# A change to a kernel

A Trainium2 kernel in Tile. Each change is traced through the code before it is run; then its result is given, and at the end why.

## The inputs

From the reference program:

~~~python
D_MODEL = 1024
BATCH = 1
SEQ = 512
DEPTH = 2
GRID_W = 64
CTX_LEN = 256
HEAD_DIM = 64
N_HEADS_A = 8
N_KV_A = 2
N_HEADS_B = 8
N_KV_B = 2
BRANCH_WIDTH = 512
CONV_K = 3
WINDOW = 128
Q_BLOCK = 128
N_BRANCH = 3
N_EXPERTS = 16
EXPERT_HIDDEN = 1024
CAPACITY_FACTOR = 2
ROPE_BASE = 10000.0
EPS = 1e-6
NEG_INF = -1e30
KV_A = N_KV_A * HEAD_DIM
KV_B = N_KV_B * HEAD_DIM
KV_END = 2 * KV_A + 2 * KV_B
OFF_QA = KV_END
OFF_QB = OFF_QA + N_HEADS_A * HEAD_DIM
OFF_CONV = OFF_QB + N_HEADS_B * HEAD_DIM
OFF_GATE = OFF_CONV + 3 * BRANCH_WIDTH
PROJ_WIDTH = OFF_GATE + N_BRANCH * D_MODEL
DEPTH_2 = 1
A_HEAD_DIM = 64
A_HEADS_PER_GROUP = 4
A_GROUPS = ((128, 1), (512, 4), (2048, 16))
A_HEADS = A_HEADS_PER_GROUP * len(A_GROUPS)
A_WIDTH = A_HEADS * A_HEAD_DIM
A_OUT = A_HEADS_PER_GROUP * A_HEAD_DIM
A_ROT_DIM = A_HEAD_DIM // 4
A_ROPE_THETA = 500000.0
B_HEADS = 8
B_NOPE = 64
B_ROPE = 32
B_QK = B_NOPE + B_ROPE
B_V = 64
B_Q_RANK = 512
B_KV_RANK = 256
B_ROPE_THETA = 10000.0
def setup_inputs(seed=0):
    out = dict(first_inputs(seed))
    for name, value in second_inputs(seed + 1).items():
        if name != "x":
            out[name + "_2"] = value
    return out
def setup_inputs(seed=0):
    import zlib
    import numpy as np
    out = dict(_drawn_inputs(seed))
    spreads = {}
    factors = {'g_mix': 3.532,
     'g_ffn': 4.627,
     'qg_a': 8.0,
     'kg_a': 8.0,
     'qg_b': 8.0,
     'kg_b': 8.0,
     'sink_b': 8.0,
     'b_gate_2': 64.0,
     'mla_q_norm_2': 22.68,
     'norm_mix_pre_2': 6.072,
     'mla_kv_norm_2': 8.0,
     'w_o_a_2': 3.127,
     'norm_mix_post_2': 8.0,
     'norm_mlp_pre_2': 8.0,
     'norm_mlp_post_2': 21.702}
    for name, (base, spread) in spreads.items():
        noise = np.random.default_rng([zlib.crc32(name.encode()), seed]).standard_normal(out[name].shape)
        drawn = base * np.exp(spread * noise) if base else spread * noise
        out[name] = __import__('jax').numpy.asarray(drawn.astype(out[name].dtype))
    for name, factor in factors.items():
        out[name] = (out[name] * factor).astype(out[name].dtype)
    return out
~~~

## The kernel

This version passes the check below. Parts that the changes do not touch are left out, as marked.

~~~python
import itertools
from contextlib import ExitStack
import numpy as np
import concourse.bass as bass
import concourse.tile as tile
from concourse import mybir
F32 = mybir.dt.float32
F32R = mybir.dt.float32r
BF16 = mybir.dt.bfloat16
U32 = mybir.dt.uint32
AF = mybir.ActivationFunctionType
ALU = mybir.AluOpType
AX = mybir.AxisListType.X
PSUM = bass.MemoryType.PSUM
# ... lines 15 to 18 left out
TC = 256
NE = 16
EPS = 1e-6
MASKED = -(2.0 ** 100)
def shape_constants():
# ... lines 24 to 41 left out
    row, col = (n // 64).astype(f), (n % 64).astype(f)
# ... lines 43 to 60 left out
class Kernel:
    def __init__(self, tc, ins, out):
        self.tc, self.nc, self.A, self.out = tc, tc.nc, ins, out
        self.background, self.later = [], []
        self.ticks, self.period, self.r, self.gain = 0, 1, {}, {}
        self.nprob, self.pin = 4, False
        self.route, self.aff = {}, {}
    def mm3(self, ps, wh, wl, xh, xl, first, last, skip=False):
        mm = self.nc.tensor.matmul
        mm(ps, wh, xh, start=first, stop=False, skip_group_check=skip)
        mm(ps, wh, xl, start=False, stop=False, skip_group_check=skip)
        mm(ps, wl, xh, start=False, stop=last, skip_group_check=skip)
    def weights(self, parts, n=1024):
# ... lines 74 to 76 left out
        raw = wp.tile([128, 1024], F32, name="raw", tag="raw", bufs=nraw)
# ... lines 78 to 96 left out
    def fm(self, W, nk, c0, ncol, xh, xl, T, consume, heads=False, arriving=False):
# ... lines 98 to 118 left out
        ps = [self.pd.tile([128, 512], F32, name="d", tag="d") for _ in range(min(n, self.nd))]
        return ps + [self.po.tile([128, 512], F32, name="o", tag="o") for _ in range(n - len(ps))]
    def tm(self, W, nk, c0, ncol, xh, xl, T, consume, arriving=False, pairs=False):
        nt = T // 128
        per = 1024 // ncol
        chunks = [(ch, min(per, nk - ch)) for ch in range(0, nk, per)]
        def product(t, ps, ch, ck, h, l, only=None):
# ... lines 126 to 129 left out
        if arriving:
            ws = [self.load_w(W, ch, ck, c0, ncol) for ch, ck in chunks]
            yield
            S = self.ps.tile([128, 1024], F32, name="S", tag="S")
# ... lines 134 to 142 left out
        elif len(chunks) <= 2:
            ws = [self.load_w(W, ch, ck, c0, ncol) for ch, ck in chunks]
# ... lines 145 to 212 left out
        ps = self.pt.tile([128, 512], F32, name="rps", tag="t")
# ... lines 214 to 233 left out
        ps = self.pt.tile([128, 512], F32, name="nps", tag="t")
# ... lines 235 to 242 left out
    def norm_split(self, x, nk, T, A, B, h, l, r=None, rows=None):
# ... lines 244 to 255 left out
    def gained(self, x, A, h, l, strided=False):
# ... lines 257 to 264 left out
    def column_rstd(self, x, r):
# ... lines 266 to 275 left out
        ps = self.pt.tile([128, 512], F32, name="nps", tag="t")
        n = r.shape[1] * r.shape[2]
        self.fold(ps, acc, slice(0, n))
        self.rstd(r.rearrange("p a t -> p (a t)"), ps[:, :n], x.shape[1] * 128)
    def column(self, acc, r):
        ps = self.pt.tile([128, 512], F32, name="nps", tag="t")
        self.fold(ps, acc, slice(0, 4))
        self.rstd(r, ps[:, :4], D)
    def fold(self, ps, acc, columns=slice(0, 8)):
        accs = acc if isinstance(acc, list) else [acc]
        for i in range(columns.start, columns.stop):
            for m, acc in enumerate(accs):
                a = acc[:, i * 128:i * 128 + 128] if i < 4 else acc[:, i - 4::4]
                self.nc.tensor.matmul(ps[:, i:i + 1], a, self.ones[:, 0:1], start=m == 0, stop=m == len(accs) - 1)
    def rows_to_cols(self, rows, n, name):
        nc = self.nc
        ps = self.pd.tile([128, 512], F32, name="cps", tag="d")
        nc.tensor.transpose(ps[:, :n], rows[:n, :], self.ident[:n, :n])
# ... lines 294 to 296 left out
    def constants(self):
        nc, A, cp = self.nc, self.A, self.cp
        self.ident = cp.tile([128, 128], F32, name="ident")
        nc.sync.dma_start(self.ident, A["k_ident"])
        self.rows = cp.tile([128, 2, NE], F32, name="rows")
        nc.gpsimd.dma_start(self.rows, A["k_rows"])
        self.identr = cp.tile([128, 128], F32R, name="identr")
        nc.vector.tensor_copy(self.identr, self.ident)
        self.identb = cp.tile([128, 128], BF16, name="identb")
        nc.vector.tensor_copy(self.identb, self.ident)
# ... lines 307 to 319 left out
    def load_layer_vectors(self, l):
        nc, A = self.nc, self.A
        rows = self.tp.tile([128, 512], F32, name="rows", tag="hn", bufs=4)[:, :128]
        def ld(r0, ap, n):
            nc.scalar.dma_start(rows[r0:r0 + n, :], ap)
# ... lines 325 to 334 left out
        return self.rows_to_cols(rows, n, f"vec{l}")
    def load_vectors_2(self):
        nc, A = self.nc, self.A
        rows = self.tp.tile([128, 512], F32, name="rows2", tag="tmp", bufs=5)[:, :128]
        n = 0
        for nm in ("norm_mix_pre_2", "b_gate_2", "mla_q_norm_2", "mla_kv_norm_2", "norm_mix_post_2",
                   "norm_mlp_pre_2", "norm_mlp_post_2"):
            r = A[nm].shape[0] // 128
            nc.scalar.dma_start(rows[n:n + r, :], A[nm].rearrange("(r p) -> r p", p=128))
            n += r
        vec = self.vec2 = self.rows_to_cols(rows, n, "vec2")
        self.hb = self.cp.tile([128, 16], F32, name="hb")
        nc.vector.tensor_scalar(self.hb, vec[:, 8:24], 0.5, None, ALU.mult)
        yield
    def silu_cond(self, vec):
        nc = self.nc
        cs = self.cs = self.cp.tile([128, 8, 2], F32, name="cs")
        for i in range(2):
            nc.scalar.activation(cs[:, :, i], vec[:, 76 + 8 * i:84 + 8 * i], AF.Silu)
        cst = self.cp.tile([128, 8, 4], F32R, name="cst")
        nc.scalar.activation(cst[:, :, 0:2], cs, AF.Copy)
        nc.vector.tensor_sub(cst[:, :, 2:4], cs, cst[:, :, 0:2])
        self.cst = cst
    def step(self):
        for g in list(self.background):
            if next(g, self) is self:
                self.background.remove(g)
            else:
                break
    def alternate(self, *gens):
        live = list(gens)
        while live:
            live = [g for g in live if next(g, self) is not self]
    def drain(self):
        while self.background:
            self.step()
    def ada(self, l, pieces):
        nc = self.nc
        W = self.A["w_ada"][l]
        vec, mod = self.vec[l], self.mod[l]
        for p in pieces:
            s = self.tp.tile([128, 32], F32, name="asum", tag="asum", bufs=2)
            for q in range(4):
                ps = self.pd.tile([128, 512], F32, name="d", tag="d")[:4, :256]
                for ch in range(0, 8, 4):
                    h, lo = self.load_w(W, ch, 4, p * 1024 + q * 256, 256)
                    for k in range(4):
                        st = self.cst[:, ch + k, :]
                        nc.tensor.matmul(ps, st, h[:, k, :], start=ch + k == 0, stop=False)
                        nc.tensor.matmul(ps, st, lo[:, k, :], start=False, stop=ch + k == 7)
                rows = self.tp.tile([4, 256], F32, name="arow", tag="arow", bufs=1)
                nc.scalar.activation(rows, ps, AF.Copy)
                pt = self.pt.tile([128, 512], F32, name="apt", tag="t")
                for j in range(2):
                    nc.tensor.transpose(pt[:, j * 4:j * 4 + 4], rows[:, j * 128:j * 128 + 128], self.ident[:4, :4])
                nc.vector.tensor_copy(s[:, q * 8:q * 8 + 8], pt[:, :8])
                if q < 3:
                    yield
            s4 = s.rearrange("p (j r) -> p j r", r=4)
            for i in range(2):
                m = mod[:, i, p * 8:p * 8 + 8]
                nc.vector.tensor_add(m, s4[:, :, i], s4[:, :, 2 + i])
                nc.vector.tensor_add(m, m, vec[:, p * 8:p * 8 + 8])
                if p in (1, 4):
                    g = vec[:, 48:56] if p == 1 else vec[:, 56:64]
                    nc.vector.tensor_scalar(m, m, 1.0, None, ALU.add)
                    nc.vector.tensor_mul(m, m, g)
            yield
    def first_ada(self, raw):
        nc = self.nc
# ... lines 405 to 432 stand in the diff
        nc = self.nc
        nt = T // 128
        ss = self.r[T] = self.cp.tile([128, 8], F32, name=f"r{T}", tag=f"r{T}")
        for t in range(nt):
            nc.sync.dma_start(tok[:, t], src[t * 128:t * 128 + 128, :])
        yield
        for t in range(nt):
            xt = tok[:, t]
            for hf in range(2):
                ps = self.pd.tile([128, 512], F32, name="xps", tag="d")
                for j in range(4):
                    k = hf * 4 + j
                    nc.tensor.transpose(ps[:, j * 128:j * 128 + 128], xt[:, k * 128:k * 128 + 128], self.ident)
# ... lines 446 to 454 left out
    def head_gain(self, l, nm, lat):
# ... lines 456 to 469 left out
        g1 = b[:, None, 0:32].to_broadcast([128, 4, 32])
        g2 = b[:, None, 32:64].to_broadcast([128, 4, 32])
# ... lines 472 to 476 left out
    def head_norm(self, raw, H, gain, t):
        nc, tp = self.nc, self.tp
        shape = lambda a: a[:, :H * 128].rearrange("p (t h d) -> p t h d", t=2, d=64)
        sq, n = (shape(tp.tile([128, 512], F32, name=nm, tag="hn", bufs=4)) for nm in ("hsq", "hn"))
        nc.scalar.activation(sq, raw, AF.Square)
        ss = self.sp.tile([128, 2, 8], F32, name="ss", tag="ss")
        ct, st = gain
        nc.vector.tensor_reduce(ss[:, 0, :2 * H], sq.rearrange("p t h d -> p (t h) d"), axis=AX, op=ALU.add)
        self.rstd(ss[:, 1, :2 * H], ss[:, 0, :2 * H], 64)
        if st is None:
            nc.vector.tensor_mul(n, raw, ct[:, None, None, :].to_broadcast([128, 2, H, 64]))
        else:
            r = shape(tp.tile([128, 512], F32, name="hr", tag="hn", bufs=4))
            half = lambda a, c: a[:, t:t + 2, None, c:c + 32].to_broadcast([128, 2, H, 32])
            nc.gpsimd.tensor_mul(r[..., 0:32], raw[..., 32:64], half(st, 0))
            nc.gpsimd.tensor_mul(r[..., 32:64], raw[..., 0:32], half(st, 32))
            nc.vector.tensor_mul(n, raw, ct[:, t:t + 2, None, :].to_broadcast([128, 2, H, 64]))
            nc.vector.tensor_add(n, n, r)
        n, r = n.rearrange("p t h d -> p (t h) d"), ss[:, 1, :2 * H, None].to_broadcast([128, 2 * H, 64])
        nc.vector.tensor_mul(n, n, r)
        return n
    def kv_consume(self, gain, kT, V):
        nc = self.nc
        def consume(t, ps):
            raw = self.tp.tile([128, 512], F32, name="kvraw", tag="hn", bufs=4)
            nc.scalar.activation(raw, ps, AF.Copy)
            rv = raw.rearrange("p (t h d) -> p t h d", t=2, d=64)
            n = self.head_norm(rv[:, :, 0:2], 2, gain, t)
            khl = self.tp.tile([128, 4, 2, 2, 64], F32R, name="khl", tag="big", bufs=2)
            nb = n[:, :, None, :].to_broadcast([128, 4, 2, 64])
# ... lines 507 to 525 left out
    def q_consume(self, gain, qT):
        nc = self.nc
        def consume(t, ps):
            raw = self.tp.tile([128, 512], F32, name="qraw", tag="hn", bufs=4)
            nc.scalar.activation(raw, ps, AF.Copy)
            n = self.head_norm(raw.rearrange("p (t h d) -> p t h d", t=2, d=64), 4, gain, t)
# ... lines 532 to 561 left out
        pt = self.pt.tile([128, 512], F32, name="ppt", tag="t")
# ... lines 563 to 581 left out
    def attend(self, i, g, qT, kT, V, ckT, cV, lat, sink, oh, ol):
        nc = self.nc
        window = sink is not None
        tiles = [] if not lat else ([t for t in (i - 1, i, i + 1) if 0 <= t < 4] if window else list(range(4)))
# ... lines 586 to 589 left out
        for h in range(4):
            if lat:
                S = self.ps.tile([128, 1024], F32, name="S", tag="S")
                Sc = S[:, 512:768]
            else:
                S = Sc = self.ps.tile([128, 512], F32, name="S", tag="Sc", bufs=2)[:, :256]
# ... lines 596 to 611 left out
        wait = None
# ... lines 613 to 621 left out
    def conv(self, l, xh, xl, T, oh, ol):
        nc = self.nc
        W = self.A["w_in"][l]
# ... lines 625 to 685 left out
    def mixer(self, l, lat, x2, x_dram, md, gd, kvc, sink, xpool, h2d, row0, xL=None, others=None):
# ... lines 687 to 690 left out
        W = self.A["w_in"][l]
# ... lines 692 to 811 left out
    def ffn_input(self, l, lat, T, x, h2d, row0):
# ... lines 813 to 815 left out
        A, B = self.mcol(l, i, 4), self.mcol(l, i, 3)
# ... lines 817 to 822 left out
        row = [self.tp.tile([128, 512], F32, name="brow", tag="hn", bufs=4) for _ in range(2)]
# ... lines 824 to 835 left out
        def put(j):
# ... lines 837 to 841 left out
            for t in range(nt):
                nc.tensor.matmul(lg[:, t], u[:, j, t * 128:t * 128 + 128], wr[:, j, :], start=j == 0 and t == 0,
                                 stop=j == 7 and t == nt - 1, skip_group_check=True)
        def finish():
            if lat:
                ps = self.ps.tile([128, 1024], F32, name="S", tag="S")
            else:
                ps = self.ps.tile([128, 512], F32, name="S", tag="Sc", bufs=2)
# ... lines 850 to 853 left out
            halves = self.cp.tile([128, nt // 2, 2, NE], F32, name="aff", tag=f"aff{i}")
            aff = halves.rearrange("p t h e -> p (t h) e")
            for t in range(nt):
                nc.vector.scalar_tensor_tensor(halves[:, t % (nt // 2), t // (nt // 2)], lg[:, t], r[:, t:t + 1], wb[:, 1, 1], ALU.mult, ALU.add)
            mx = self.sp.tile([128, 2, nt], F32, name="mx", tag="mx", bufs=1)
            nc.vector.tensor_reduce(mx[:, 0], aff, axis=AX, op=ALU.max)
            nc.vector.tensor_sub(aff, aff, mx[:, 0, :, None].to_broadcast([128, nt, NE]))
            nc.scalar.activation(aff, aff, AF.Exp)
            nc.vector.tensor_reduce(mx[:, 1], aff, axis=AX, op=ALU.add)
            nc.vector.reciprocal(mx[:, 1], mx[:, 1])
            nc.vector.tensor_mul(aff, aff, mx[:, 1, :, None].to_broadcast([128, nt, NE]))
            self.aff[i] = halves
            if i == 1 or l == 1:
                for _ in self.top_k(lat):
                    pass
            for t in range(nt):
                tok = self.tp.tile([128, 1024], F32, name="tok", tag="big", bufs=2)
                for hf in range(2):
                    ps = self.pt.tile([128, 512], F32, name="hpt", tag="t")
                    for j in range(4):
                        nc.tensor.transpose(ps[:, j * 128:j * 128 + 128], u[:, hf * 4 + j, t * 128:t * 128 + 128],
                                            self.ident)
                    o = tok[:, hf * 512:hf * 512 + 512]
                    if i == l == 0:
                        nc.vector.scalar_tensor_tensor(o, ps, r[:, t:t + 1], row[hf], ALU.mult, ALU.add)
                    elif l == 0:
                        nc.scalar.activation(o, ps, AF.Copy, scale=r[:, t:t + 1])
                        nc.gpsimd.tensor_add(o, o, row[hf])
                    else:
                        ov = o.rearrange("t (c i p) -> t c i p", c=2, i=2)
                        pv, rv = (a.rearrange("t (c p i) -> t c i p", c=2, i=2) for a in (ps, row[hf]))
# ... lines 885 to 888 left out
    def top_k(self, lat, pool=None):
# ... lines 890 to 896 left out
        if pool is None:
            lg = [self.tp.tile([2 * NE, T], F32, name="lg", tag="tmp", bufs=5)[:, :H] for j in range(3)]
            small = self.tp.tile([2 * NE, 2 * cap + 256], F32, name="topk", tag="hn", bufs=4)
# ... lines 900 to 905 left out
        pt = self.pd.tile([128, 512], F32, name="apt", tag="d")
        for t in range(H // 128):
            nc.tensor.transpose(pt[:2 * NE, t * 128:t * 128 + 128], aff[:, t].rearrange("p h e -> p (h e)"), self.ident)
# ... lines 909 to 912 left out
        for j in range(cap // 8):
            js = slice(j * 8, j * 8 + 8)
# ... lines 915 to 921 left out
        both = small[:, 2 * cap:].rearrange("e (j r c) -> e j r c", j=2, r=rep)
        nc.vector.tensor_copy(both[:, 0], idx[:, None, :].to_broadcast([2 * NE, rep, cap]))
        nc.vector.tensor_copy(both[:, 1], val[:, None, :].to_broadcast([2 * NE, rep, cap]))
        pt = self.pd.tile([128, 512], F32, name="rpt", tag="d")
        for j in range(2):
            nc.tensor.transpose(pt[:, j * 2 * NE:(j + 1) * 2 * NE], both[:, j].rearrange("e r c -> e (r c)"),
                                self.ident[:2 * NE, :2 * NE])
# ... lines 929 to 936 left out
        nc.vector.tensor_scalar(b[:, 0], rv[:, 0], float(H), None, ALU.add)
# ... lines 938 to 941 left out
    def slots(self, lat, ctx):
        nc, cp = self.nc, self.cp
        rm = self.rows
# ... lines 945 to 950 left out
        if ctx is not None:
            nc.vector.tensor_mul(t[:, 1], rm[:, 1], ctx[:, 0])
            cidx = cp.tile([128, NE // 4], F32, name="cidx", tag="cidx")
            nc.vector.tensor_reduce(cidx, t[:, 1].rearrange("p (i j) -> p i j", j=4), axis=AX, op=ALU.add)
            nc.vector.scalar_tensor_tensor(t[:, 1], rm[:, 1], float(TL), t[:, 1], ALU.mult, ALU.add)
            nc.vector.tensor_add(t[:, 0], t[:, 0], t[:, 1])
        gidx = cp.tile([128, NE], U32, name="gidx", tag="gidx")
        nc.vector.tensor_copy(gidx, t[:, 0])
        return gidx, pidx, cidx
    def experts(self, l, xL, xCd, h2d):
        nc, A = self.nc, self.A
# ... lines 962 to 967 stand in the diff
            iota = kp.tile([128, TL], F32, name="iota")
            nc.scalar.dma_start(iota, A["k_iota"])
            xC = kp.tile([128, 8, TC], F32, name="xCe")
            def product(ps, x, W):
                xh, xl = x
                for c in range(4):
                    raw = rp.tile([128, 2, 1024], F32, name="eraw")
                    nc.sync.dma_start(raw, W[c * 256:c * 256 + 256, :].rearrange("(k p) f -> p k f", p=128))
                    h = wp.tile([128, 2, 1024], F32R, name="eh", tag="eh")
                    lo = wp.tile([128, 2, 1024], F32R, name="el", tag="el")
                    nc.scalar.activation(h, raw, AF.Copy)
                    nc.vector.tensor_sub(lo, raw, h)
                    for i in range(2):
                        k = c * 2 + i
                        for f in range(2):
                            fs = slice(f * 512, f * 512 + 512)
                            self.mm3(ps[:, fs], xh[:, k, :], xl[:, k, :], h[:, i, fs], lo[:, i, fs], k == 0, k == 7)
                    yield
            def turned(src, nm):
                th = xp.tile([128, 8, 128], F32R, name=nm + "h", tag=nm + "h")
                tl = xp.tile([128, 8, 128], F32R, name=nm + "l", tag=nm + "l")
                src = src if not callable(src) else src()
                for hf in range(2):
                    pt = pm.tile([128, 4, 128], F32, name="ept", tag="d", bufs=2)
                    for j in range(4):
                        k = hf * 4 + j
                        nc.tensor.transpose(pt[:, j], src[:, k * 128:k * 128 + 128], self.ident)
                    ks = slice(hf * 4, hf * 4 + 4)
# ... lines 996 to 998 left out
            def gather(e):
                xs = xp.tile([128, 1024], F32, name="xs", tag="xs")
# ... lines 1001 to 1004 left out
            def put(nm, e, ps, rows, gates, bufs):
# ... lines 1006 to 1009 left out
                gt = gates[rows, 1, e:e + 1]
                nc.scalar.activation(yh[rows], ps[rows], AF.Copy, scale=gt)
                nc.vector.scalar_tensor_tensor(y2[rows], ps[rows], gt, yh[rows].bitcast(F32), ALU.mult, ALU.subtract)
            def one_hot(T, idx, nm):
                hot = xp.tile([128, T], F32R, name=nm, tag=nm, bufs=2 if nm == "hot" else 1)
                nc.vector.tensor_scalar(hot, iota[:, :T], idx, None, ALU.is_equal)
                return hot
            def scatter(parts, T, x, gt2, last):
                acc = xp.tile([128, 1024], F32, name="xs", tag="xs") if last else None
                for f in range(8):
                    fs = slice(f * 128, f * 128 + 128)
# ... lines 1021 to 1031 left out
                    nc.vector.scalar_tensor_tensor(x[:, f, :], pt[:, :T], gt2[:, f:f + 1], x[:, f, :], ALU.mult, ALU.add)
                    if last:
                        a = acc[:, f % 2 * T:f % 2 * T + T]
                        sq = xp.tile([128, 1024], F32, name="sa", tag="sa")[:, :T] if f > 1 else a
# ... lines 1036 to 1039 left out
                if last:
                    r = self.r[T] = self.cp.tile([128, 8], F32, name=f"r{T}", tag=f"r{T}")
                    ps = pm.tile([128, 512], F32, name="nps", tag="d", bufs=2)
                    cs = slice(0, T // 128)
                    self.fold(ps, [acc[:, i * T:i * T + T] for i in range(2)], cs)
                    self.rstd(r[:, cs], ps[:, cs], D)
                    yield
            def finish(e, ps):
                q = e // 4
                put(f"yp{e // 2 % 2}", e, ps, slice(64 * (e % 2), 64 * (e % 2) + 64), lat, 2)
                r = (2, 0, 3, 1)[e % 4]
                put("yc", e, ps, slice(32 * r, 32 * r + 32), ctx, 1)
                if e % 4 == 3:
                    parts = [(yl.pop((f"yp{i}", 0)), yl.pop((f"yp{i}", 1)),
                              one_hot(TL, pidx[:, 2 * q + i:2 * q + i + 1], "hot")) for i in range(2)]
                    self.background.append(scatter(parts, TL, xL, self.mcol(l, 0, 5), q == 3))
                    part = (yl.pop(("yc", 0)), yl.pop(("yc", 1)), one_hot(TC, cidx[:, q:q + 1], "hotc"))
                    self.background.append(scatter([part], TC, xC, self.mcol(l, 1, 5), q == 3))
            def run(g, n=4):
                for _ in range(n):
                    next(g)
# ... lines 1061 to 1066 left out
            for e in range(-1, NE):
# ... lines 1068 to 1077 left out
                if more:
                    s = xp.tile([128, 1024], F32, name="sa", tag="sa")
# ... lines 1080 to 1082 left out
                if e < 0:
                    self.tc.keep_in_program_order(nc.gpsimd.dma_start(xC, xCd))
# ... lines 1085 to 1089 left out
                    pup = pu.tile([128, 1024], F32, name="pup", tag="u")
                    run(product(pup, x, A["w_e_up"][l, e + 1]))
                    nc.vector.tensor_mul(s, s, pup)
            self.drain()
            nc.gpsimd.dma_start(xCd, xC)
    def last_experts(self, l, xL, h2d):
        nc, A = self.nc, self.A
        with ExitStack() as es:
            P = lambda n, b, **k: self.pool(es, n, b, **k)
# ... lines 1099 to 1104 stand in the diff
            nc.vector.tensor_copy(gidx, self.slots(lat, None)[1])
            iota = kp.tile([128, TL], F32, name="iota")
            nc.scalar.dma_start(iota, A["k_iota"])
            halves = (slice(0, 64), slice(64, 128))
            stretch = lambda a: a.rearrange("r (c p i) -> r c i p", c=2, i=2)
            ordered = lambda a: a.rearrange("r (c i p) -> r c i p", c=2, i=2)
            def product(ps, x, W):
                for c in range(4):
                    raw = next(raws).tile([128, 2, 1024], F32, name="eraw")
                    nc.sync.dma_start(raw, W[c * 256:c * 256 + 256, :].rearrange("(p i) f -> p i f", i=2))
                    for i in range(2):
                        k = c * 2 + i
                        for j in range(2):
                            nc.tensor.matmul(ps[halves[j], :], x(k), raw[:, i, j * 512:j * 512 + 512], start=k == 0,
                                             stop=k == 7, skip_group_check=True)
                    yield
            def pair(n):
                xs = xp.tile([128, 1024], F32, name="xs", tag="xs")
                nc.gpsimd.indirect_dma_start(out=xs, out_offset=None, in_=h2d,
                                             in_offset=bass.IndirectOffsetOnAxis(ap=gidx[:, n:n + 1], axis=0))
                x = xp.tile([128, 8, 128], F32, name="xt", tag="xt")
                for hf in range(2):
                    pt = pm.tile([128, 4, 128], F32, name="ept", tag="d", bufs=5)
                    for j in range(4):
                        k = hf * 4 + j
                        nc.tensor.transpose(pt[:, j], xs[:, k * 128:k * 128 + 128], self.ident)
                    nc.scalar.activation(x[:, hf * 4:hf * 4 + 4], pt, AF.Copy)
                return [lambda k, h=h: x[:, k, h] for h in halves]
            def turned(s):
                pt = pm.tile([128, 4, 128], F32, name="apt", tag="d", bufs=5)
                for m in range(4):
                    nc.tensor.transpose(pt[:, m], s[:, m * 128:m * 128 + 128], self.ident)
                a = xp.tile([128, 4, 128], F32, name="at", tag="at")
                nc.scalar.activation(a, pt, AF.Copy)
                return lambda k: a[:, k % 4, halves[k // 4]]
            def scatter(ys, hot, gt2, last):
                acc = xp.tile([128, 1024], F32, name="xs", tag="xs") if last else None
                for f0 in (0, 4):
# ... lines 1143 to 1145 left out
                    for m in range(4):
                        f = f0 + m
                        nc.vector.scalar_tensor_tensor(xL[:, f, :], pts[m], gt2[:, f:f + 1], xL[:, f, :], ALU.mult, ALU.add)
                        if last:
                            a = acc[:, f % 2 * TL:f % 2 * TL + TL]
                            sq = xp.tile([128, TL], F32, name="sq", tag="s") if f > 1 else a
# ... lines 1152 to 1155 left out
                if last:
                    r = self.r[TL] = self.cp.tile([128, 8], F32, name=f"r{TL}", tag=f"r{TL}")
                    ps = pm.tile([128, 512], F32, name="nps", tag="d", bufs=5)
                    cs = slice(4, 8)
                    self.fold(ps, [acc[:, i * TL:i * TL + TL] for i in range(2)], cs)
                    self.rstd(r[:, cs], ps[:, cs], D)
                    yield
            def finish(e, ps):
                ys = []
                for j, m in enumerate(halves):
# ... lines 1166 to 1168 left out
                    nc.vector.scalar_tensor_tensor(y[halves[1 - j]], ps[m], gt, y[m].bitcast(F32), ALU.mult, ALU.subtract)
                    ys.append(y)
                hot = xp.tile([128, TL], F32R, name="hot", tag="hot")
                nc.vector.tensor_scalar(hot, iota, lat[:, 0, e:e + 1], None, ALU.is_equal)
                self.background.append(scatter(ys, hot, self.mcol(l, 0, 5), e == NE - 1))
            def run(g, n=4):
                for _ in range(n):
                    next(g)
# ... lines 1177 to 1182 left out
            for e in range(-1, NE):
# ... lines 1184 to 1192 left out
                if more:
                    s = xp.tile([128, 512], F32, name="s", tag="s")
# ... lines 1195 to 1206 left out
    def pool(self, es, n, b=1, **k):
        if k.get("space") is not DRAM:
            k["reuse_waits"] = "tile"
        return es.enter_context(self.tc.tile_pool(name=n, bufs=b, **k))
    def open_dense(self, es, d=3, t=2, nraw=2, nw=3, **k):
# ... lines 1212 to 1214 left out
        self.tp, self.sp = self.pool(es, "tmp", 2), self.pool(es, "small", 4)
        if not k:
            self.wps = [(self.pool(es, "w", 3), nraw, nw)]
        self.pt, self.ps = self.pool(es, "pt", t, space=PSUM), self.pool(es, "ps", 1, space=PSUM)
        self.pd, self.po = self.pool(es, "pd", d, space=PSUM), self.pool(es, "po", 1, space=PSUM)
    def attention_pools(self, es, **k):
        self.ap, self.pp, self.hp = self.pool(es, "at", **k), self.pool(es, "pp", 2, **k), self.pool(es, "hp", 2, **k)
    def first_block(self):
        nc, A = self.nc, self.A
        dp = self.dp
        xLd = dp.tile([128, 8, TL], F32, name="xLd")
        xCd = dp.tile([128, 8, TC], F32, name="xCd")
# ... lines 1227 to 1232 left out
        self.vec, self.mod = {}, {}
        for l in range(2):
            self.mod[l] = self.cp.tile([128, 2, 48], F32, name=f"mod{l}")
        xL = None
        for l in range(2):
            first = l == 0
            with ExitStack() as es:
                if first:
                    kvp = self.pool(es, "ckv")
                with ExitStack() as e1:
# ... lines 1243 to 1247 left out
                    if first:
                        self.constants()
                        self.vec[0] = self.load_layer_vectors(0)
                        self.silu_cond(self.vec[0])
# ... lines 1252 to 1263 left out
                    def arrive():
                        xc = self.ap.tile([128, 8, TC], F32, name="xC", tag="qT", bufs=2)
                        def lat(rows):
                            self.norm_split(xL, 8, TL, self.mcol(l, 0, 1), self.mcol(l, 0, 0), hl[0], hl[1], r, rows)
                        if first:
                            tok = [self.hx.tile([128, 4, D], F32, name="tok", tag="x" + c) for c in "hl"]
                            ada = self.first_ada(self.op.tile([128, 4, 1024], F32, name="wada", tag="o"))
# ... lines 1271 to 1273 left out
                            next(ctx)
                            r = self.spread(self.r[TL], TL)
                            next(ada)
                            next(ada)
                            for _ in ctx:
                                pass
                        else:
                            nc.gpsimd.dma_start(xc, xCd)
                        hl[:] = [self.hx.tile([128, 8, TL], F32R, name="h" + c, tag="x" + c) for c in "hl"]
                        if first:
                            lat(range(4))
                            yield
                            next(ada)
                            yield
                            next(ada)
# ... lines 1289 to 1297 left out
                        for c in (range(4), range(4, 8)):
                            self.norm_split(xc, 8, TC, self.mcol(l, 1, 1), self.mcol(l, 1, 0), h[:, 0], h[:, 1], r, c)
                            yield
                        if first:
                            nc.gpsimd.dma_start(xCd, xc)
                            for i in range(2):
                                nc.gpsimd.dma_start(hCd[i], h[:, i].bitcast(F32))
                        for y in range(2):
                            yield from ctx_kv(y, h[:, 0], h[:, 1])
                    if first:
# ... lines 1308 to 1314 stand in the diff
                        self.attention_pools(e1)
                        fp, xcp, self.op = (self.pool(e1, n) for n in ("fp", "xc", "o"))
                        self.hx = self.pool(e1, "hx", side="right")
                        more = self.pool(e1, "w1"), 2, 2
                        self.open_dense(e1, nraw=3, nw=3, side="right")
                        self.wps.append(more)
                        hh = self.hx.tile([128, 8, TC], F32R, name="hh", tag="xh")
                        hl = self.hx.tile([128, 8, TC], F32R, name="hl", tag="xl")
                        nc.sync.dma_start(hh.bitcast(F32), hCd[0])
                        nc.sync.dma_start(hl.bitcast(F32), hCd[1])
# ... lines 1325 to 1336 stand in the diff
                self.last_experts(l, xL, h2d)
        return xL
    def load_w_seg(self, W, k0, nk, c0, seg, nseg, step):
        n = nseg * seg
        src = W[k0 * 128:(k0 + nk) * 128, c0:c0 + nseg * step].rearrange("(k p) (i f) -> p k i f", p=128, f=step)
        v = lambda t: t[:, :nk * n].rearrange("p (k i f) -> p k i f", k=nk, f=seg)
        h, l = self.weights([(lambda t, k=k: v(t)[:, k], src[:, k, :, :seg]) for k in range(nk)], nk * n)
        f = lambda t: t[:, :nk * n].rearrange("p (k f) -> p k f", k=nk)
        return f(h), f(l)
    def small_rotary(self, x, tab, t, half):
# ... lines 1347 to 1351 left out
        cos = tab[:, t, 0, None, :].to_broadcast([128, H, half])
        sin = tab[:, t, 1, None, :].to_broadcast([128, H, half])
# ... lines 1354 to 1374 left out
    def dilated_heads(self, jp, hh, hl, pool, r, r8, parts):
        nc = self.nc
        W = self.A["w_in_2"]
# ... lines 1378 to 1382 left out
        def rotated(t, ps, scale):
            raw = self.tp.tile([128, 384], F32, name="draw", tag="hn", bufs=4)
            nc.scalar.activation(raw, ps, AF.Copy, scale=scale[:, t:t + 1])
            v = raw.rearrange("p (h d) -> p h d", d=64)
# ... lines 1387 to 1395 left out
        def k(t, ps):
            v = rotated(t, ps, r)
            for c in range(0, 6, 2):
                hl_ = self.pp.tile([128, 4, 2, 64], F32R, name="dk", tag="big", bufs=2)
                nb = v[:, c:c + 2, None, :].to_broadcast([128, 2, 2, 64])
# ... lines 1401 to 1405 left out
        def val(t, ps):
            raw = self.tp.tile([128, 384], F32, name="vraw", tag="hn", bufs=4)
            nc.scalar.activation(raw, ps, AF.Copy, scale=r[:, t:t + 1])
            v = raw.rearrange("p (g a d) -> p g a d", g=3, d=64)
            nc.scalar.activation(V[:, t, :, 0::3], v, AF.Copy)
            nc.vector.tensor_sub(V[:, t, :, 1:3], v, V[:, t, :, 0::3])
        for nm in parts:
            part, fn = {"k": (1, k), "q": (0, q), "v": (2, val)}[nm]
            c0 = part * 768 + jp * 128
            ps = self.accumulators(3)
            if nm == "v":
                ps.append(self.pt.tile([128, 512], F32, name="vps", tag="t"))
            else:
                ps.append(self.ps.tile([128, 1024], F32, name="S", tag="S"))
            for ch in range(0, 8, 2):
                h, l = self.load_w_seg(W, ch, 2, c0, 128, 3, 256)
                for t in range(4):
                    for kk in range(2):
                        ts = slice(t * 128, t * 128 + 128)
                        self.mm3(ps[t][:, :384], hh[:, ch + kk, ts], hl[:, ch + kk, ts], h[:, kk], l[:, kk],
                                 ch + kk == 0, ch + kk == 7)
                if ch == 6:
# ... lines 1428 to 1430 left out
    def pv_chunk(self, blocks, o, vs, first, last):
        nc = self.nc
        pt = self.pt.tile([128, 512], F32, name="ppt", tag="t")
        for i in range(4):
            nc.tensor.transpose(pt[:, i * 128:i * 128 + 128], blocks[i], self.ident)
# ... lines 1436 to 1440 left out
        def products():
            for i, v in enumerate(vs):
                cs = slice(i * n, i * n + n)
                nc.tensor.matmul(o[:, cs], v, ph[:, cs], start=first, stop=False, skip_group_check=True)
                nc.tensor.matmul(o[:, cs], v, pl[:, cs], start=False, stop=last, skip_group_check=True)
        return products
    def join_head(self, o, par, oh, ol):
        nc = self.nc
        m, c = slice(64 * par, 64 * par + 64), slice(64 - 64 * par, 128 - 64 * par)
# ... lines 1450 to 1455 left out
    def dilated_attend(self, par, qT, kT, V, oh, ol, ready):
        nc = self.nc
        probs = []
        for c in range(4):
            cs = slice(c * 128, c * 128 + 128)
            S = self.ps.tile([128, 1024], F32, name="S", tag="S")
            for g, c0, ks, m0, n in ((0, 0, slice(0, 512), (3 - c) * 128, 512), (1, 512, cs, 896, 128),
                                     (2, 640, cs, 1024, 128)):
                q, k, o = qT[:, g * 2 + par, cs], kT[:, g * 2 + par], S[:, c0:c0 + n]
# ... lines 1465 to 1471 left out
        wait = None
# ... lines 1473 to 1494 left out
        for c0, n, off, rr in ((2304, 4, 24, rq), (2816, 2, 28, rk)):
# ... lines 1496 to 1516 left out
        ps = self.pd.tile([128, 512], F32, name="d", tag="d")
# ... lines 1518 to 1522 left out
        pt = self.pt.tile([128, 512], F32, name="kpt", tag="t")
# ... lines 1524 to 1531 left out
    def mla_heads(self, n, qn, kn, kpe, rq, rk, pool, heads):
        nc, A = self.nc, self.A
# ... lines 1534 to 1543 left out
        def q(t, ps):
            raw = self.tp.tile([128, 384], F32, name="mraw", tag="hn", bufs=4)[:, :192]
# ... lines 1546 to 1563 left out
    def mla_scores(self, h, qT, kT, V, probs):
        nc = self.nc
        scale = 96.0 ** -0.5
        for i in range(4):
            S = self.ps.tile([128, 512], F32, name="S3", tag="S3", bufs=2)
# ... lines 1569 to 1582 left out
        wait = None
# ... lines 1584 to 1593 left out
    def second_block(self, x):
        nc, A = self.nc, self.A
# ... lines 1596 to 1600 left out
        with ExitStack() as es:
# ... lines 1602 to 1607 left out
            vec = self.vec2
            self.nprob, self.pin = 4, False
            with ExitStack() as e1:
                op = self.pool(e1, "o2")
                hx, kp = self.pool(e1, "hx", side="right"), self.pool(e1, "rope2")
# ... lines 1613 to 1711 left out
            with ExitStack() as e1:
                hx, fp, gp = self.pool(e1, "hx"), self.pool(e1, "ff"), self.pool(e1, "hid", 2)
# ... lines 1714 to 1726 left out
                def tokens():
# ... lines 1728 to 1739 left out
                    keep.append(self.xlp.tile([128, 4, 1024], F32, name="htok", tag="x"))
# ... lines 1741 to 1746 left out
                for g in range(4):
# ... lines 1748 to 1754 left out
                    def add(j, ps):
# ... lines 1756 to 1823 left out
~~~

## The check

Each version is built for the chip and then run in the instruction-level simulator with its race detector on. The run must end, and the outputs must be finite and agree with the reference within bounds. A version can fail by a data race, a semaphore race, a deadlock, NaN or inf, wrong values, a read of memory that it has not written, or a refusal by the build. The simulator fills memory that was never written with NaN and refuses most reads of bytes that still belong to an earlier tile. Tile gives a tile its slot at its first write; tiles of one tag take their slots in the order in which the code first writes them, while other ready work may be reordered; a deadlock over slots is found when the kernel is built. The race detector takes semaphore waits and drains, with what follows from them, as order. Queue order serves between TensorE's matmuls and transposes, except in the row-tile case below; on another engine it does not order a compute instruction's write after an earlier compute instruction's read, whatever the distance. It also counts as data races, when nothing orders them, two engines on one PSUM bank and 32-partition quadrant, reads included; two matmuls from different row tiles of one tiling mode into one bank and quadrant; and two Pool instructions in which different Q7 cores both read or both write the same 16 partitions, the cores being counted from each operand's start partition. A wait on an engine's compute instruction covers its earlier compute instructions. Most reads of SBUF or PSUM bytes last written under another tensor's name are refused, padding included.

## Change 1, to the kernel above

~~~diff
--- before.py
+++ after.py
@@ -405,28 +405,60 @@
         vec, mod = self.vec[0], self.mod[0]
         n = 0
         for q in range(4):
-            for p in (1, 0):
-                ps = self.pd.tile([128, 512], F32, name="d", tag="d")[:2, :256]
-                c0 = p * 1024 + q * 256
-                for ch in range(0, 8, 4):
+            ps = self.pd.tile([128, 512], F32, name="d", tag="d")[:, :256]
+            for ch in range(0, 8, 4):
+                ws = []
+                for p in (1, 0):
                     w = raw[:, n % 4].rearrange("p (k f) -> p k f", k=4)
                     n += 1
+                    c0 = p * 1024 + q * 256
                     nc.sync.dma_start(w, self.A["w_ada"][0][ch * 128:ch * 128 + 512, c0:c0 + 256]
                                       .rearrange("(k p) f -> p k f", p=128))
-                    for k in range(4):
-                        nc.tensor.matmul(ps, self.cs[:, ch + k, :], w[:, k], start=ch + k == 0, stop=ch + k == 7)
-                rows = self.tp.tile([4, 256], F32, name="arow", tag="arow", bufs=1)[:2]
-                nc.scalar.activation(rows, ps, AF.Copy)
-                pt = self.pt.tile([128, 512], F32, name="apt", tag="t")
+                    ws.append(w)
+                for k in range(4):
+                    for h, w in zip((0, 64), ws):
+                        nc.tensor.matmul(ps[h:h + 2], self.cs[:, ch + k, :], w[:, k], start=ch + k == 0,
+                                         stop=ch + k == 7, skip_group_check=True)
+            rows = self.tp.tile([128, 256], F32, name="arow", tag="arow", bufs=1)
+            pt = self.pt.tile([128, 512], F32, name="apt", tag="t")
+            for h, p in ((0, 1), (64, 0)):
+                nc.scalar.activation(rows[h:h + 2], ps[h:h + 2], AF.Copy)
                 for j in range(2):
-                    nc.tensor.transpose(pt[:, j * 2:j * 2 + 2], rows[:, j * 128:j * 128 + 128], self.ident[:2, :2])
-                c = slice(p * 8 + q * 2, p * 8 + q * 2 + 2)
-                b = lambda a: a[:, None, :].to_broadcast([128, 2, 2])
-                nc.vector.tensor_add(mod[:, :, c], pt[:, :4].rearrange("p (j i) -> p i j", i=2), b(vec[:, c]))
-                if p == 1:
-                    nc.vector.tensor_scalar(mod[:, :, c], mod[:, :, c], 1.0, None, ALU.add)
-                    nc.vector.tensor_mul(mod[:, :, c], mod[:, :, c], b(vec[:, 48 + q * 2:50 + q * 2]))
+                    nc.tensor.transpose(pt[:, p * 4 + j * 2:p * 4 + j * 2 + 2], rows[h:h + 2, j * 128:j * 128 + 128],
+                                        self.ident[h:h + 2, h:h + 2])
+                self.modulation(0, p, pt[:, p * 4:p * 4 + 4], q * 2, 2)
             yield
+    def modulation(self, l, p, ps, j0, n):
+        nc = self.nc
+        vec, mod = self.vec[l], self.mod[l]
+        c = slice(p * 8 + j0, p * 8 + j0 + n)
+        b = lambda a: a[:, None, :].to_broadcast([128, 2, n])
+        nc.vector.tensor_add(mod[:, :, c], ps.rearrange("p (j i) -> p i j", i=2), b(vec[:, c]))
+        if p in (1, 4):
+            g = (48 if p == 1 else 56) + j0
+            nc.vector.tensor_scalar(mod[:, :, c], mod[:, :, c], 1.0, None, ALU.add)
+            nc.vector.tensor_mul(mod[:, :, c], mod[:, :, c], b(vec[:, g:g + n]))
+    def ada_between(self, l, p, raw, pz, rp):
+        nc = self.nc
+        halves = (slice(0, 2), slice(64, 66))
+        ps = pz.tile([128, 512], F32, name="zps", tag="za")
+        for c in range(4):
+            w = raw()
+            nc.sync.dma_start(w, self.A["w_ada"][l][c * 256:c * 256 + 256, p * 1024:p * 1024 + 1024]
+                              .rearrange("(i p) f -> p i f", p=128))
+            for i in range(2):
+                k = c * 2 + i
+                for j, h in enumerate(halves):
+                    nc.tensor.matmul(ps[h], self.cs[:, k, :], w[:, i, j * 512:j * 512 + 512], start=k == 0, stop=k == 7,
+                                     skip_group_check=True)
+        rows = rp.tile([128, 512], F32, name="zrow", tag="zrow")
+        pt = pz.tile([128, 512], F32, name="zpt", tag="zb")
+        for j, h in enumerate(halves):
+            nc.scalar.activation(rows[h], ps[h], AF.Copy)
+            for m in range(4):
+                n = (j * 4 + m) * 2
+                nc.tensor.transpose(pt[:, n:n + 2], rows[h, m * 128:m * 128 + 128], self.ident[h, h])
+        self.modulation(l, p, pt[:, :16], 0, 8)
     def mcol(self, l, i, p):
         return self.mod[l][:, i, p * 8:p * 8 + 8]
     def load_transposed(self, src, T, dst, tok):
@@ -962,6 +994,11 @@
         with ExitStack() as es:
             P = lambda n, b, **k: self.pool(es, n, b, **k)
             rp, wp, xp, yp, kp = P("er", 5), P("ew", 3), P("ex", 2), P("ey", 2), P("ek", 1)
+            with ExitStack() as e0:
+                pz = self.pool(e0, "pz", space=PSUM)
+                pz.tile([128, 1024], F32, name="zgap")
+                for m, p in ((0, 5), (1, 0), (1, 1)):
+                    self.ada_between(m, p, lambda: rp.tile([128, 2, 1024], F32, name="eraw"), pz, kp)
             pa, pu, py, pm = (P(n, 1, space=PSUM) for n in ("pa", "pu", "py", "pm"))
             lat, ctx = self.route[0], self.route[1]
             gidx, pidx, cidx = self.slots(lat, ctx)
@@ -1099,6 +1136,10 @@
             raws = [(P("era", 8, side="right"), 8), (P("erb", 10, side="right"), 10)]
             raws = itertools.cycle([p for p, n in raws for _ in range(n)])
             kp, yp, xp = P("ek", 1), P("ey", 2), P("ex", 2)
+            with ExitStack() as e0:
+                pz = self.pool(e0, "pz", space=PSUM)
+                pz.tile([128, 1024], F32, name="zgap")
+                self.ada_between(l, 5, lambda: next(raws).tile([128, 2, 1024], F32, name="eraw"), pz, kp)
             pa, pu, py, pm = (P(n, 1, space=PSUM) for n in ("pa", "pu", "py", "pm"))
             lat = self.route[0]
             gidx = kp.tile([128, NE // 2], U32, name="gpair")
@@ -1308,7 +1349,7 @@
                         xL = self.xlp.tile([128, 8, TL], F32, name="xL", tag="x")
                     hl = []
                     self.nprob = 5
-                    self.background, self.ticks, self.period = [self.ada(l, (2, 3, 4, 5))], -6, 3
+                    self.background, self.ticks, self.period = [self.ada(l, (2, 3, 4))], -6, 4
                     xL = self.mixer(l, True, hl, xLd, mLd, gLd, kvc, sink, self.xlp, h2d, 0, xL, arrive())
                 if first:
                     with ExitStack() as e1:
@@ -1325,12 +1366,12 @@
                         def vectors():
                             self.vec[1] = self.load_layer_vectors(1)
                             yield
-                        self.background = [self.top_k(True, fp), vectors(), self.load_vectors_2(), self.ada(1, (0, 1))]
+                        self.background = [self.top_k(True, fp), vectors(), self.load_vectors_2()]
                         self.ticks, self.period = -15, 2
                         self.nprob = 8
                         xC = self.mixer(0, False, [hh, hl], xCd, mCd, gCd, kvc, sink, xcp, h2d, TL)
                         self.drain()
-                        nc.gpsimd.dma_start(xCd, xC)
+                        nc.scalar.dma_start(xCd, xC)
             if first:
                 self.experts(l, xL, xCd, h2d)
             else:
~~~

### Trace

1. The hunks, in order.
- `first_ada`: pieces p=1 and p=0 now share one `pd` tile `ps` ([128,256], tag "d"), at partitions 0:2 and 64:66. `rows` (tag "arow") grows to [128,256]. One `pt` tile (tag "t") per q takes the transposes of both halves. New helpers are `modulation` and `ada_between` (PSUM tags "za", "zb", SBUF tag "zrow").
- `experts`: a new PSUM pool `pz` holds `zgap` [128,1024]; `ada_between` runs for (0,5), (1,0), (1,1) with `eraw` tiles from `rp`.
- `last_experts`: the same pool, with `ada_between(l, 5)`.
- Latent mixer: the background `ada` loses piece 5, and the period goes from 3 to 4.
- Context mixer: `self.ada(1, (0, 1))` is removed, and the `xCd` store moves from the gpsimd queue to the scalar queue.

2. `raw` slots in `first_ada`. For q=0, ch=0 uses n=0,1 (slots 0,1) and ch=4 uses n=2,3 (slots 2,3). For q=1, n=4..7 reuses slots 0..3, and q=3 ends with n=12..15. Each `ws` pair is consumed by the `for k` loop before its slot comes round again, and Tile places the write-after-read wait on the tile `raw`. There is still one `yield` per q, four in all, which matches the four `next(ada)` calls printed in `arrive`.

3. Accumulation in `ps`. `ps[0:2]` lies in quadrant 0 and `ps[64:66]` in quadrant 2 of one bank. Can the second `start=True` at ch+k=0 clear the first group's bits? The Trainium skill, "PSUM — Partial Sum Buffer", states that a first matmul clears only the quadrants it writes and that groups in different quadrants of a bank are independent. Both matmuls take `self.cs[:, ch + k, :]` and `w[:, k]` from partition 0 with K=128, so they share a row position and differ only in column tile. The sums are right: `zip((0, 64), ws)` puts p=1 at h=0 and p=0 at h=64, and `((0, 1), (64, 0))` reads them back the same way.

4. Operands after the sums. `nc.scalar.activation(rows[h:h + 2], ps[h:h + 2], AF.Copy)` starts at partition 0 or 64 on both sides, and it writes exactly the rows that the transposes read. `self.ident[64:66, 64:66]` is a 2×2 identity block starting at partition 64, the same start as `rows[64:66]`. `ident` is written by the DMA in `constants`, before `arrive`.

5. The transposes in `first_ada`, q=0, all into one `pt`, which is one bank.
- h=0, p=1: columns 4:6 and 6:8, operands from partition 0, K=2, output on 128 partitions. This is row tile 0.
- `self.modulation(0, 1, pt[:, 4:8], 0, 2)`: VectorE `tensor_add` reads `pt`.
- h=64, p=0: columns 0:2 and 2:4, operands from partition 64. This is row tile 64, writing the same bank and all four quadrants.

Do two row tiles write one bank unordered? The `tensor_add` stands between them in program order. It waits for the h=0 transposes as their reader. Tile serializes a same-bank pair of two engines within one tensor, so the first h=64 transpose waits on that `tensor_add`. The chain TensorE → VectorE → TensorE orders the two row tiles. The placement of the `modulation` call inside the `for h, p` loop closes this suspicion, for every q.

6. Values in `modulation`. For q=3, p=1: c = 8+6 = 14:16 and g = 48+6 = 54:56, equal to the old `vec[:, 48 + q * 2:50 + q * 2]`. For `ada_between`, n=8 and j0=0: column (j*4+m)*2+i holds feature block j*4+m and condition i, which `"p (j i) -> p i j"` unpacks to [128,2,8]. For (1,1), g=48:56 equals the `p == 1` branch of `ada`. For p=5 there is no gain, as in `ada`.

7. Sums in `ada_between`. With c=0..3 and i=0,1, k runs 0..7, and weight row c*256+i*128+p matches `cs[:, k]`. j=0 writes `ps[0:2]` from columns 0:512 and j=1 writes `ps[64:66]` from columns 512:1024. Each output is 512 fp32, one bank wide, in its own quadrant, with K=128 from partition 0. The reasoning of step 3 holds here.

8. Transposes in `ada_between`, first call (0,5), with `pt` = "zpt", one bank.
- j=0: `nc.scalar.activation(rows[0:2], ps[0:2], AF.Copy)`, call it A0. Then four transposes go into columns 0:2, 2:4, 4:6, 6:8, with operands `rows[0:2]` and `ident[0:2, 0:2]`, in row tile 0.
- j=1: the activation A1 on partitions 64:66. Then four transposes go into columns 8:10 to 14:16, with operands from partition 64, in row tile 64.
- `self.modulation(l, p, pt[:, :16], 0, 8)` stands after the loop.

All eight have K=2 and 128 output partitions, so they share one tiling mode, one bank and all four quadrants. The Trainium skill, "TensorE: Matmul & The Clock Gate", states that the row position follows the operands' start partition and that matmuls in distinct row groups run concurrently. What orders the fourth transpose (columns 6:8) before the fifth (columns 8:10)? The fifth waits for A1. A1 waits for the last `ps[64:66]` matmul, which was issued before any transpose, so that wait covers none of them. Must A1 wait for the j=0 transposes as readers of `rows`? They read partitions 0:2 and A1 writes 64:66, so no byte is shared. No other engine touches `pt` between the two groups, unlike step 5. Between two TensorE instructions Tile gives queue order only, and the check does not accept queue order across row tiles. The columns being disjoint does not help, since the rule is per bank and quadrant. The fourth and fifth transposes are an unordered pair in one bank, and the same pair recurs in all four calls.

9. PSUM space. `pz` needs at most `zgap` 2 banks + "za" 1 + "zb" 1 = 4 of 8, and it closes before `pa`, `pu`, `py`, `pm` open. `zgap` is never written, so it may take no slot, and nothing reads it. The builder's handling of an unwritten tile is not in the printed lines. `zrow` adds 2 KiB per partition and `arow` stays at 1 KiB; the SBUF total cannot be formed.

10. Moved producers. `mod[0]` piece 5 is read in `scatter` through `self.mcol(l, 0, 5)`, traced after the new block. Pieces (1,0) and (1,1) need `vec[1]`, written by `vectors()`, which finishes at the latest under `self.drain()` before `experts`. Their readers are the layer-1 `norm_split` calls, which come later. `raws` cycles over 8+10 entries and simply starts four further on. The removed `ada` pieces carry only their own tile waits. The `xCd` store is F32 to F32, a plain copy legal from ScalarE, and `xCd` is a pool tile, so the gpsimd load in `experts` waits on it.

11. Weighing. `first_ada` is ordered by the `modulation` read between its halves, and the values, operands and producers check out. The fault in step 8 does not depend on the schedule, because no wait links the row-tile-0 and row-tile-64 transposes into "zpt". The smaller risks are a build refusal over space or `zgap`, and a tracker coarse enough to make A1 wait on the readers of `rows`. The forecast is a PSUM bank conflict, reported as a data race at the first `ada_between` call in `experts`.

Verdict before the run: it fails with a data race (chance of passing: 22 in 100).

### Result

The version failed with a data race.

~~~text
PsumBankConflict: PSUM bank conflict (core 0): PE WRITE(zpt_9551) and the earlier PE WRITE(zpt_9551) both use PSUM bank 3, partitions 0-31, and nothing orders them: the earlier instruction is PE instruction #5214 and engine PE is only synchronized with PE instructions through #5210. PSUM collision: two Tensor Engine matmuls from different row tiles (stationary operands at SBUF partitions 0 and 64, tiling mode 32x128) write the same PSUM bank quadrant (partitions 0-127 and 0-127) without ordering. The PE array runs different row tiles of one tiling mode concurrently; on trn2 this is NRT error 1004 (PSUM_COLLISION) at 4 or more fp32 columns per matmul and silently wrong sums at 1-2 columns.
Prior Instruction I-9556 :  PE Matmult out=[dt.float32@zpt_9551_set+6:[[512, 128], [1, 2]]] in=[dt.float32@ident_117_set:[[128, 2], [1, 2]], dt.float32@zrow_9550_set+384:[[512, 2], [1, 128]]] start_tensor_calc=True stop_tensor_calc=True is_transpose=True tile_size=(32, 128) tile_position=(0, 0) 
Current Instruction I-9558 :  PE Matmult wait:S[Activation_49]>=743 out=[dt.float32@zpt_9551_set+8:[[512, 128], [1, 2]]] in=[dt.float32@ident_117_set+8256:[[128, 2], [1, 2]], dt.float32@zrow_9550_set+32768:[[512, 2], [1, 128]]] start_tensor_calc=True stop_tensor_calc=True is_transpose=True tile_size=(32, 128) tile_position=(64, 0) 
~~~

## Trying a fix

Step 8 found this fault. I-9556 at `zpt`+6, row tile 0, is its fourth transpose; I-9558 at +8, row tile 64, is its fifth, whose only wait is `Activation_49`, A1. A VectorE read of `pt` between the halves supplies the missing order, as in `first_ada`.

~~~diff
--- before.py
+++ after.py
@@ -459,5 +459,5 @@
                 n = (j * 4 + m) * 2
                 nc.tensor.transpose(pt[:, n:n + 2], rows[h, m * 128:m * 128 + 128], self.ident[h, h])
-        self.modulation(l, p, pt[:, :16], 0, 8)
+            self.modulation(l, p, pt[:, j * 8:j * 8 + 8], j * 4, 4)
     def mcol(self, l, i, p):
         return self.mod[l][:, i, p * 8:p * 8 + 8]
~~~

The `tensor_add` on `pt[:, 0:8]` waits for the row-tile-0 transposes, and the row-tile-64 transposes wait for it through the shared bank. Each half holds four feature blocks: `j0` is 0 or 4, `g` is 48 or 52 for (1,1), and all eight columns are still written. No tile or byte is added. The next call's `zpt` waits for the last reader. What remains is a hidden fault later in the experts or in the moved `xCd` store; a pass is likely. Chance of passing: 86 in 100.

The patched version passed the check.

The run confirms that a read of `pt` between the halves, with the wait it brings, is the order that was missing; the patched version was not run on a chip. The patch cures the fault: it holds the second group of transposes until the first has been read. One eight-block `modulation` call becomes two four-block calls. `first_ada` already has such a read and needs no mending. The moved `xCd` store was not tested alone.

## Why change 1 failed

The deciding rule stands in the message and in the Trainium skill, "PSUM — Partial Sum Buffer": writes from different row tiles of one tiling mode into one bank and quadrant need ordering by software. Before the change, `rows` and `self.ident[:2, :2]` started at partition 0, so the transposes shared a row tile and queue order sufficed.

A chip is exposed too: that page reports silently wrong sums at 1 to 2 fp32 columns, and these outputs have 2. The overlap on a chip was not run.

The trace in hindsight. Step 8 decided it. Step 5 rested on Tile serializing the `modulation` read against the next transpose; the patched version takes the same order into `ada_between`, and its pass bears that step out for both places. Step 9 rested on unprinted handling of `zgap`; the build accepted it and the added space. The failing run also settles step 11's other doubt: the second activation did not wait on the j=0 transposes, or its wait would have covered them. The trace named no second fault, and the patched version showed none.

To carry over. When a change packs several transposes or small-K matmuls into one PSUM tile, list each one's operand start partition. Where the starts put them in different row tiles of one tiling mode (0 and 64 here) and outputs share a bank and quadrant, find the wait that links them, since TensorE queue order does not serve across row tiles.
